# A change to a kernel

A Trainium2 kernel in raw Bass. Each change is traced through the code before it is run; then its result is given, and at the end why.

## The inputs

From the reference program:

~~~python
D_MODEL = 1024
BATCH = 1
SEQ = 256
DEPTH = 2
D_MIX = D_MODEL
POOL_WIDTH = D_MIX // 4
POOL_WINDOWS = (2, 4, 8, 16)
POOL_GROUP_DIM = POOL_WIDTH // len(POOL_WINDOWS)
NSA_WIDTH = D_MIX - POOL_WIDTH
N_Q_HEADS = 8
HEAD_DIM = NSA_WIDTH // N_Q_HEADS
N_KV_GROUPS = 2
HEADS_PER_GROUP = N_Q_HEADS // N_KV_GROUPS
KV_WIDTH = N_KV_GROUPS * HEAD_DIM
N_BRANCHES = 3
CMP_STRIDE = 16
CMP_BLOCK = 2 * CMP_STRIDE
SLC_BLOCK = 64
N_SELECT = 16
WINDOW = 512
Q_BLOCK = 128
D_FF = 2816
D_IN = POOL_WIDTH + NSA_WIDTH + 6 * KV_WIDTH + N_BRANCHES * N_Q_HEADS
ALPHA = (2.0 * DEPTH) ** 0.25
BETA = (8.0 * DEPTH) ** -0.25
LN_EPS = 1e-5
NEG_BIG = -1e30
SEL_BIG = 1e30
GRID_W = 64
CTX_LEN = 256
HEAD_DIM_2 = 64
A_Q_HEADS = 8
A_KV_HEADS = 2
B_HEADS = 4
B_KEY_DIM = 128
B_VAL_DIM = 128
HGRN_CHUNK = 32
C_HEADS = 16
NA_ROWS = 8
NA_COLS = 16
CONV_W = 3
ROPE_THETA = 10000.0
EPS = 1e-6
ATTN_SCALE = HEAD_DIM_2 ** -0.5
HGRN_SCALE = B_KEY_DIM ** -0.5
N_EVEN = (DEPTH + 1) // 2
def setup_inputs(seed=0):
    out = dict(first_inputs(seed))
    for name, value in second_inputs(seed + 1).items():
        if name != "x":
            out[name + "_2"] = value
    return out
def setup_inputs(seed=0):
    import zlib
    import numpy as np
    out = dict(_drawn_inputs(seed))
    spreads = {}
    factors = {'pool_scale': 8.0,
     'cmp_pos_k': 57.01,
     'cmp_pos_v': 8.0,
     'even_q_norm_2': 6.966,
     'even_k_norm_2': 8.0,
     'odd_rpb_2': 8.0,
     'ffn_conv_b_2': 4.206}
    for name, (base, spread) in spreads.items():
        noise = np.random.default_rng([zlib.crc32(name.encode()), seed]).standard_normal(out[name].shape)
        drawn = base * np.exp(spread * noise) if base else spread * noise
        out[name] = jnp.asarray(drawn.astype(out[name].dtype))
    for name, factor in factors.items():
        out[name] = (out[name] * factor).astype(out[name].dtype)
    return out
~~~

## The kernel

This version passes the check below. Parts that the changes do not touch are left out, as marked.

~~~python
from contextlib import ExitStack, contextmanager
import numpy as np
import concourse.bass as bass
from concourse import mybir
class Buffers:
    pass
class Conv:
    def __init__(self, tap, bias):
        self.tap, self.bias = tap, bias
F32 = mybir.dt.float32
F32R = mybir.dt.float32r
ALU = mybir.AluOpType
ACT = mybir.ActivationFunctionType
AX = mybir.AxisListType
ds = bass.ds
P = 128
D = 1024
FT = D // P
S = 256
# ... lines 20 to 23 left out
NF = D_FF // P
# ... lines 25 to 35 left out
KVW = NG * HD
# ... lines 37 to 72 left out
def shape_constants():
# ... lines 74 to 85 left out
    for g, w in enumerate(POOL_WINDOWS):
# ... lines 87 to 99 left out
    for n, h in enumerate(LEVELS):
# ... lines 101 to 105 left out
        if 2 * h <= SUB:
            for d, pairs in enumerate((same & (u % (2 * h) < h) & late, same & (u % (2 * h) >= h) & ~late)):
# ... lines 108 to 161 left out
def params_phase(nc, k, w, ahead):
    names = ["ahead_in", "zeroed", "c_zeroed", "rows_in", "consts_in", "turned", "x_in", "x_turned", "x_used", "par_ready"]
    with ExitStack() as ctx:
# ... lines 165 to 173 left out
        with phase(nc, names) as (block, s):
# ... lines 175 to 208 left out
            def _(act):
# ... lines 210 to 219 left out
                for n, name in enumerate(("c", "c_ctx")):
                    act.activation(k.c_pad[:, :, n], k.par[:, PAR[name]:PAR[name] + FT], ACT.Silu)
# ... lines 222 to 230 left out
def ln_vector(dve, k, s, t, par_g, par_b):
# ... lines 232 to 243 left out
    for f in (2, 3, 6, 7):
        dve.wait_ge(s["ln_turned"], f // 2 + 1)
        dve.tensor_scalar(k.x_T[:, f, 0:S], turned(k, f), par_g(f), par_b(f), ALU.mult, ALU.add)
def ln_scalar(act, k, s, t, par_g, par_b):
    for tt in range(TT):
# ... lines 249 to 251 left out
        act.activation(t.z[:, tt, BANK:D], k.ps[:, 2 * tt + 1, :], ACT.Identity, bias=t.shift[:, tt:tt + 1],
                       scale=t.rstd[:, tt:tt + 1]).then_inc(s["z1_ready"], 1)
    for f in (0, 1, 4, 5):
        act.wait_ge(s["ln_turned"], f // 2 + 1)
        act.activation(k.x_T[:, f, 0:S], turned(k, f), ACT.Identity, bias=par_b(f), scale=par_g(f))
# ... lines 257 to 266 left out
def ln_buffers(nc, ctx):
    def sb(name, shape):
        return ctx.enter_context(nc.sbuf_tensor(f"{name}_{nc.next_id()}", shape, F32))
# ... lines 270 to 282 left out
        made, at = st * TT + tt + 1, 4 * st + 2 * tt
# ... lines 284 to 292 left out
        made, at = st * TT + tt + 1, 4 * st + 2 * tt
# ... lines 294 to 297 left out
def post_add(dve, k, s, gain, cols, st=0, bank=4):
    for f in range(FT):
        dve.wait_ge(s["po_turned"], st * (FT // 2) + f // 2 + 1)
        dve.scalar_tensor_tensor(k.x_T[:, f, cols:cols + S], turned(k, f, bank), gain(f), k.x_T[:, f, cols:cols + S],
                                 ALU.mult, ALU.add)
def post_vector(dve, k, s, t, gain, cols, st=0, bank=4):
    post_scale(dve, k, s, t, st)
    post_add(dve, k, s, gain, cols, st, bank)
def first_tiles(nc, ctx):
    got = Buffers()
    got.gu = [ctx.enter_context(nc.sbuf_tensor(f"w_gu{n}_{nc.next_id()}", [P, 2, FT, P], F32)) for n in range(2)]
    got.dn = [ctx.enter_context(nc.sbuf_tensor(f"w_dn{n}_{nc.next_id()}", [P, D], F32)) for n in range(2)]
    return got
def first_loads(tiles, w_gate, w_up, w_down):
    got = []
    for n in range(2):
# ... lines 314 to 320 stand in the diff
    PAIRS = (NF - 8) // 2
# ... lines 322 to 334 stand in the diff
        h_lo = [sb(f"h_lo{n}", [P, S], F32R) for n in range(2)]
        cv = [sb(f"conv{n}", [P, 2, S]) for n in range(2)] if conv else None
        wm = sb("w_mod", [P, 2, MODG, MODW]) if mod else None
        cst = sb("mod_c", [P, MODROWS]) if mod else None
        mod_rows = sb("mod_rows", [P, 2, MODW]) if mod else None
# ... lines 340 to 347 stand in the diff
                if mod:
                    turn(0, True)
                with eng.Fori(0, PAIRS) as j:
                    for n in range(2):
                        step(j * 2 + (4 + n), n, None)
                    if mod:
                        turn(j + 1, False)
                for t in range(NF - 4, NF):
                    step(t, t % 2, t)
            @block.sync
            def _(sp):
                def load_gu(i, n):
                    sp.dma_start(wgu[n][:, 0, :, :], w_gate[i]).then_inc(gu_in[n], 16)
# ... lines 361 to 369 left out
                        load_dn(n, n)
                with sp.Fori(0, NF // 2 - 1) as j:
                    for n in range(2):
                        sp.wait_ge(s["gu_split"], j * 2 + n + 1)
                        load_gu(j * 2 + (n + 2), n)
                        sp.wait_ge(s["dn_split"], j * 2 + n + 1)
                        load_dn(j * 2 + (n + 2), n)
                if reloads:
                    sp.wait_ge(s["gu_split"], NF)
                    sp.wait_ge(s["dn_split"], NF)
                load_ahead(sp, s, ahead)
            @block.tensor
            def _(pe):
# ... lines 383 to 393 stand in the diff
                            if p == 0:
                                pe.wait_ge(s["w_hi"], a + 1)
                            if p == 1:
                                pe.wait_ge(s["gate0_split"] if a == 0 else s["gu_split"], 1)
# ... lines 398 to 406 stand in the diff
                    for tt in range(TT):
                        for c in range(2):
                            for p, (h, wt) in enumerate(((h_hi, dn_hi), (h_hi, dn_lo), (h_lo, dn_hi))):
                                last = pe.matmul(k.ps[:, 2 * tt + c, :], h[n][:, tt * P:(tt + 1) * P], wt[n][:, c * BANK:(c + 1) * BANK],
                                                 start=(first and p == 0), stop=(end and p == 2), skip_group_check=True)
                        if end:
                            last.then_inc(s["tile_done"], 1)
                    if not end:
                        last.then_inc(s["down_done"], 1)
                def mod_turn(f, first):
                    pe.wait_ge(s["c_staged"], f + 1)
                    for half in range(2):
                        pe.wait_ge(s[f"wm{half}_in"], f * 16 + 16)
                        for j in range(MODG):
                            last = pe.matmul(k.ps[j * MODROWS:(j + 1) * MODROWS, 6 + half, 0:MODW], cst[:, :], wm[:, half, j, :],
                                             start=first, stop=False, skip_group_check=True)
                        last.then_inc(s["mod_done"], 1)
                def mod_to_columns():
                    pe.wait_ge(s["mod_kept"], 2)
                    for half in range(2):
                        for i in range(MODT):
# ... lines 428 to 435 stand in the diff
                        gate_up(t, n)
                    if mod and fixed == NF - 3:
                        mod_to_columns()
                    if fixed is None or fixed >= 1:
                        down(t - 1, 1 - n, first=(fixed == 1 and not ln))
                if ln:
                    for tt in range(TT):
                        for f in range(FT):
                            pe.matmul(k.ps[:, 2 * tt + f // 4, f % 4 * P:(f % 4 + 1) * P], k.x_T[:, f, tt * P:(tt + 1) * P],
                                      k.alpha[:, :], start=(f % 4 == 0), stop=False, skip_group_check=True)
                tiles(pe, step, mod_turn)
                down(LAST, LAST % 2, end=True)
                turn_tensor(pe, k, s, t_ln.z, s["ln_turned"] if ln else s["po_turned"])
            @block.scalar
            def _(act):
                def hi_gu(t, n, a, fixed):
                    if a == 0:
                        act.wait_ge(gu_in[n], 16 * (fixed - n) + 32 if fixed is not None else (t - n) * 16 + 32)
                    act.activation(gu_hi[n][:, a, :, :], wgu[n][:, a, :, :], ACT.Copy).then_inc(s["w_hi"], 1)
                def hi_dn(t, n, fixed):
                    act.wait_ge(dn_in[n], 8 * (fixed - n) + 16 if fixed is not None else (t - n) * 8 + 16)
                    act.activation(dn_hi[n][:, :], wdn[n][:, :], ACT.Copy).then_inc(s["w_hi"], 1)
# ... lines 458 to 469 stand in the diff
                            act.wait_ge(s["mod_done"], t - (3 - half))
                            load_mod((t - 2) // 2, half)
                    if mod and fixed == NF - 4:
                        act.wait_ge(s["mod_done"], 2 * FT)
                        for half in range(2):
                            act.activation(mod_rows[:, half, :], k.ps[:, 6 + half, 0:MODW], ACT.Copy).then_inc(s["mod_kept"], 1)
                    if more_gu:
                        hi_gu(t + 2, n, 0, None if fixed is None else fixed + 2)
                    if conv is not None:
# ... lines 479 to 484 stand in the diff
                    if more_dn:
                        act.wait_ge(s["down_done"], t)
                        hi_dn(t + 1, 1 - n, None if fixed is None else fixed + 1)
                def load_mod(f, half):
                    act.dma_start(wm[:, half, :, :].rearrange("p j n -> p (j n)"), mod[0](f, half)).then_inc(s[f"wm{half}_in"], 16)
                if mod:
                    for half in range(2):
                        load_mod(0, half)
                for n in range(2):
                    hi_gu(n, n, 0, n)
                    hi_gu(n, n, 1, n)
                for n in range(2):
                    hi_dn(n, n, n)
# ... lines 498 to 503 left out
            def _(pool):
                for f in range(FT):
                    pool.wait_ge(s["x_hi"], f + 1)
                    pool.tensor_tensor(x_lo[:, f, :], src(f), x_hi[:, f, :].bitcast(F32), ALU.subtract).then_inc(s["x_lo"], 1)
# ... lines 508 to 511 left out
                        pool.tensor_copy(cst[:, :].unsqueeze(1), k.c_pad[:, ds(j + 1, 1), :]).then_inc(s["c_staged"], 1)
            @block.vector
            def _(dve):
                def lo_gu(n, a, made, first=False):
                    dve.wait_ge(s["w_hi"], made)
                    last = dve.tensor_tensor(gu_lo[n][:, a, :, :], wgu[n][:, a, :, :], gu_hi[n][:, a, :, :].bitcast(F32), ALU.subtract)
                    if a == 1:
                        last.then_inc(s["gu_split"], 1)
                    if first:
                        last.then_inc(s["gate0_split"], 1)
                def lo_dn(n, made):
                    dve.wait_ge(s["w_hi"], made)
                    dve.tensor_tensor(dn_lo[n][:, :], wdn[n][:, :], dn_hi[n][:, :].bitcast(F32), ALU.subtract).then_inc(s["dn_split"], 1)
                def step(t, n, fixed):
# ... lines 526 to 543 stand in the diff
                        dve.wait_ge(s["act_done"], t + 1)
                        dve.tensor_tensor(hid[n][:, :], sil[n][:, :], cv[n][:, 0, :], ALU.mult).then_inc(s["h_full"], 1)
                    if more_gu:
                        lo_gu(n, 1, made + 2)
                    dve.wait_ge(s["h_hi"], t + 1)
                    dve.tensor_tensor(h_lo[n][:, :], hid[n][:, :], h_hi[n][:, :].bitcast(F32), ALU.subtract).then_inc(s["h_ready"], 1)
                    if more_dn:
                        lo_dn(1 - n, made + (3 if more_gu else 1))
                    if mod and fixed == NF - 2:
                        dve.wait_ge(s["mod_turned"], 1)
                        for half in range(2):
                            dve.tensor_tensor(mod[1](half), k.ps[:, 6 + half, 0:MODW].rearrange("p (i j s) -> p j i s", i=MODT, j=MODG)[:, :, :, 0:2],
                                              mod[2](half), ALU.add)
                for f in range(FT):
                    dve.tensor_copy(x_hi[:, f, :], src(f)).then_inc(s["x_hi"], 1)
# ... lines 559 to 568 left out
def ffn_both_phase(nc, k, b, w_gate, w_up, w_down, conv, gains, loaded, ahead):
    names = ["gu0_in", "gu1_in", "dn0_in", "dn1_in", "x_hi", "x_lo_early", "x_lo_late", "w_hi", "gate0_split", "gu_split", "dn_split", "gu_done",
             "mid_ready", "mid_step", "act_done", "h_full", "h_hi", "h_ready", "down_done", "pair0_in", "pair1_in", "pair_hi", "pair_lo", "pair_done",
# ... lines 572 to 576 left out
    T = S + CTX
    with ExitStack() as ctx:
        def sb(name, shape, dt=F32):
            return ctx.enter_context(nc.sbuf_tensor(f"{name}_{nc.next_id()}", shape, dt))
        x_hi = nc.alloc_sbuf_tensor_at(f"both_x_hi_{nc.next_id()}", [P, FT, T], F32R, offset=b.y_at)
        x_lo = nc.alloc_sbuf_tensor_at(f"both_x_lo_{nc.next_id()}", [P, FT, T], F32R, offset=b.h_at)
        ctx_hid = b.bias[:, :, :, :].rearrange("p h j c -> p (h j c)")[:, 0:NF * CTX].rearrange("p (i t) -> p i t", t=CTX)
        wgu, wdn = loaded.gu, loaded.dn
        gu_hi = [sb(f"gu_hi{n}", [P, 2, FT, P], F32R) for n in range(2)]
        gu_lo = [sb(f"gu_lo{n}", [P, 2, FT, P], F32R) for n in range(2)]
        dn_hi = [sb(f"dn_hi{n}", [P, D], F32R) for n in range(2)]
        dn_lo = [sb(f"dn_lo{n}", [P, D], F32R) for n in range(2)]
        sil = [sb(f"silu{n}", [P, T]) for n in range(2)]
        hid = [sb(f"hid{n}", [P, S]) for n in range(2)]
# ... lines 591 to 594 left out
        cv = [sb(f"conv{n}", [P, 2, 2, S]) for n in range(2)]
        t_ln = ln_buffers(nc, ctx)
        with phase(nc, names) as (block, s):
            gu_in, dn_in, pair_in = ([s[f"{x}0_in"], s[f"{x}1_in"]] for x in ("gu", "dn", "pair"))
            def gu(n, a):
                return k.ps[:, 4 + 2 * n + a, :]
            def streams(n, a):
                return gu(n, a).rearrange("p (s t) -> p s t", s=2)
# ... lines 603 to 613 left out
            def _(sp):
# ... lines 615 to 617 left out
                with sp.Fori(0, NF // 2 - 1) as j:
                    for n in range(2):
                        i = j * 2 + (n + 2)
                        sp.wait_ge(s["gu_split"], j * 2 + n + 1)
                        sp.dma_start(wgu[n][:, 0, :, :], w_gate[i]).then_inc(gu_in[n], 16)
                        sp.dma_start(wgu[n][:, 1, :, :], w_up[i]).then_inc(gu_in[n], 16)
                        sp.wait_ge(s["dn_split"], j * 2 + n + 1)
                        sp.dma_start(wdn[n][:, :], w_down[i]).then_inc(dn_in[n], 16)
                for i in range(NF // 2):
                    if i < 2:
                        sp.wait_ge(s["gu_split"], NF - 1 + i)
# ... lines 629 to 631 left out
                sp.wait_ge(s["gu_done"], NF)
                load_ahead(sp, s, ahead)
            @block.tensor
            def _(pe):
                def gate_up(t, n):
                    pe.wait_ge(s["gu_split"], t + 1)
                    for a in range(2):
                        for f in range(FT):
                            for p, (wt, x) in enumerate(((gu_hi, x_hi), (gu_hi, x_lo), (gu_lo, x_hi))):
                                last = pe.matmul(gu(n, a), wt[n][:, a, f, :], x[:, f, :], start=(f == 0 and p == 0), stop=(f == FT - 1 and p == 2))
                    last.then_inc(s["gu_done"], 1)
                def first_gate_up():
                    for p, (wt, x) in enumerate(((gu_hi, x_hi), (gu_lo, x_hi), (gu_hi, x_lo))):
                        for a in range(2):
                            if p == 0:
                                pe.wait_ge(s["w_hi"], a + 1)
                            if p == 1:
                                pe.wait_ge(s["gate0_split"] if a == 0 else s["gu_split"], 1)
                            for f in range(FT):
                                if a == 0 and p == 0:
                                    pe.wait_ge(s["x_hi"], f + 1)
                                if a == 0 and p == 2:
                                    pe.wait_ge(s["x_lo_early"] if f < HF else s["x_lo_late"], f % HF + 1)
                                last = pe.matmul(gu(0, a), wt[0][:, a, f, :], x[:, f, :], start=(f == 0 and p == 0),
                                                 stop=(f == FT - 1 and p == 2), skip_group_check=True)
                    last.then_inc(s["gu_done"], 1)
                def down(t, n, first=False, end=False):
                    pe.wait_ge(s["dn_split"], t + 1)
                    pe.wait_ge(s["h_ready"], t + 1)
                    for tt in range(TT):
                        for c in range(2):
                            for p, (h, wt) in enumerate(((h_hi, dn_hi), (h_hi, dn_lo), (h_lo, dn_hi))):
                                last = pe.matmul(k.ps[:, 2 * tt + c, :], h[n][:, tt * P:(tt + 1) * P], wt[n][:, c * BANK:(c + 1) * BANK],
                                                 start=(first and p == 0), stop=(end and p == 2), skip_group_check=True)
# ... lines 666 to 669 left out
                def step(t, n, fixed):
                    if fixed is None or fixed >= 2:
                        pe.wait_ge(s["h_full"], t - 1)
# ... lines 673 to 676 left out
                    if fixed is None or fixed >= 1:
                        down(t - 1, 1 - n, first=(fixed == 1))
                def down_pair(i):
                    n, end = i % 2, i == NF // 2 - 1
                    pe.wait_ge(s["pair_lo"], i + 1)
                    for tt in range(TT):
                        for a in range(2):
                            for c in range(2):
                                for p, (h, wt) in enumerate(((ch_hi, gu_hi), (ch_hi, gu_lo), (ch_lo, gu_hi))):
                                    last = pe.matmul(k.ps[:, 4 + 2 * tt + c, :], h[n][:, a, tt * P:(tt + 1) * P],
                                                     pair(wt, n)[:, a, c * BANK:(c + 1) * BANK], start=(i == 0 and a == 0 and p == 0),
                                                     stop=(end and a == 1 and p == 2), skip_group_check=True)
# ... lines 689 to 694 left out
                pe.wait_ge(s["h_full"], NF)
# ... lines 696 to 703 left out
            def _(act):
                def hi_gu(t, n, a, fixed):
                    if a == 0:
                        act.wait_ge(gu_in[n], 16 * (fixed - n) + 32 if fixed is not None else (t - n) * 16 + 32)
                    act.activation(gu_hi[n][:, a, :, :], wgu[n][:, a, :, :], ACT.Copy).then_inc(s["w_hi"], 1)
                def hi_dn(t, n, fixed):
                    act.wait_ge(dn_in[n], 8 * (fixed - n) + 16 if fixed is not None else (t - n) * 8 + 16)
                    act.activation(dn_hi[n][:, :], wdn[n][:, :], ACT.Copy).then_inc(s["w_hi"], 1)
                def hi_pair(i):
# ... lines 713 to 716 left out
                    for a in range(2):
                        act.activation(pair(gu_hi, n)[:, a, :], pair(wgu, n)[:, a, :], ACT.Copy).then_inc(s["pair_hi"], 1)
                    act.activation(ch_hi[n][:, :, :], ctx_hid[:, 2 * i:2 * i + 2, :], ACT.Copy).then_inc(s["pair_hi"], 1)
                def step(t, n, fixed):
                    more_gu = fixed is None or fixed + 2 <= LAST
                    more_dn = fixed is None or 1 <= fixed < LAST
                    act.wait_ge(s["gu_done"], t + 1)
                    for a in range(2):
                        act.activation(cv[n][:, a, :, :].rearrange("p s t -> p (s t)"), gu(n, a), ACT.Identity, bias=conv.bias(t, a),
                                       scale=conv.tap(1, t, a)).then_inc(s["mid_ready"], 1)
                    if more_gu:
                        hi_gu(t + 2, n, 0, None if fixed is None else fixed + 2)
                    act.wait_ge(s["mid_step"], t * 4 + 4)
                    act.activation(sil[n][:, :], cv[n][:, 1, :, :].rearrange("p s t -> p (s t)"), ACT.Silu).then_inc(s["act_done"], 1)
                    if more_gu:
                        hi_gu(t + 2, n, 1, None if fixed is None else fixed + 2)
                    act.wait_ge(s["h_full"], t + 1)
                    act.activation(h_hi[n][:, :], hid[n][:, :], ACT.Copy).then_inc(s["h_hi"], 1)
                    if more_dn:
                        act.wait_ge(s["down_done"], t)
                        hi_dn(t + 1, 1 - n, None if fixed is None else fixed + 1)
                    if fixed is not None and fixed >= NF - 2:
# ... lines 739 to 750 left out
            def _(pool):
                for f in range(HF):
                    pool.wait_ge(s["x_hi"], f + 1)
                    pool.tensor_tensor(x_lo[:, f, :], b.h_T[:, f, :], x_hi[:, f, :].bitcast(F32), ALU.subtract).then_inc(s["x_lo_early"], 1)
            @block.vector
            def _(dve):
                def lo_gu(n, a, made, first=False):
                    dve.wait_ge(s["w_hi"], made)
                    last = dve.tensor_tensor(gu_lo[n][:, a, :, :], wgu[n][:, a, :, :], gu_hi[n][:, a, :, :].bitcast(F32), ALU.subtract)
                    if a == 1:
                        last.then_inc(s["gu_split"], 1)
                    if first:
                        last.then_inc(s["gate0_split"], 1)
                def lo_dn(n, made):
                    dve.wait_ge(s["w_hi"], made)
                    dve.tensor_tensor(dn_lo[n][:, :], wdn[n][:, :], dn_hi[n][:, :].bitcast(F32), ALU.subtract).then_inc(s["dn_split"], 1)
                def lo_pair(i):
                    n = i % 2
                    for a in range(2):
                        dve.wait_ge(s["pair_hi"], 3 * i + a + 1)
                        dve.tensor_tensor(pair(gu_lo, n)[:, a, :], pair(wgu, n)[:, a, :], pair(gu_hi, n)[:, a, :].bitcast(F32), ALU.subtract)
# ... lines 772 to 774 left out
                def step(t, n, fixed):
# ... lines 776 to 778 left out
                    dve.wait_ge(s["mid_ready"], t * 2 + 2)
                    for a in range(2):
                        dve.scalar_tensor_tensor(cv[n][:, a, :, 1:S], streams(n, a)[:, :, 0:S - 1], conv.tap(0, t, a),
                                                 cv[n][:, a, :, 1:S], ALU.mult, ALU.add).then_inc(s["mid_step"], 1)
                    for a in range(2):
                        dve.wait_ge(s["mid_step"], t * 4 + (a + 1))
                        dve.scalar_tensor_tensor(cv[n][:, a, :, 0:S - 1], streams(n, a)[:, :, 1:S], conv.tap(2, t, a),
                                                 cv[n][:, a, :, 0:S - 1], ALU.mult, ALU.add).then_inc(s["mid_step"], 1)
                    if more_gu:
                        lo_gu(n, 0, made + 1)
                    dve.wait_ge(s["act_done"], t + 1)
                    dve.tensor_tensor(ctx_hid[:, t:t + 1, :] if fixed is not None else ctx_hid[:, ds(t, 1), :], sil[n][:, S:T].unsqueeze(1),
                                      cv[n][:, 0, 1:2, :], ALU.mult)
                    dve.tensor_tensor(hid[n][:, :], sil[n][:, 0:S], cv[n][:, 0, 0, :], ALU.mult).then_inc(s["h_full"], 1)
# ... lines 793 to 795 left out
                    dve.tensor_tensor(h_lo[n][:, :], hid[n][:, :], h_hi[n][:, :].bitcast(F32), ALU.subtract).then_inc(s["h_ready"], 1)
# ... lines 797 to 800 left out
                for f in range(FT):
                    dve.tensor_copy(x_hi[:, f, :], b.h_T[:, f, :]).then_inc(s["x_hi"], 1)
                for a in range(2):
                    lo_gu(0, a, a + 1, first=(a == 0))
                for f in range(HF, FT):
                    dve.wait_ge(s["x_hi"], f + 1)
                    dve.tensor_tensor(x_lo[:, f, :], b.h_T[:, f, :], x_hi[:, f, :].bitcast(F32), ALU.subtract).then_inc(s["x_lo_late"], 1)
# ... lines 808 to 818 left out
def out_phase(nc, k, chunks, ln=None, post=None, ahead=(), stream=None, raw=None):
    names = ["w0_in", "w1_in", "w2_in", "hi_made", "lo_made", "chunk_done", "ahead_in"] + (LN_SEMS if ln else POST_SEMS)
    LAST = len(chunks) - 1
    SLOTS = 3
    with ExitStack() as ctx:
        def sb(name, shape):
            return ctx.enter_context(nc.sbuf_tensor(f"{name}_{nc.next_id()}", shape, F32R))
        w_hi, w_lo = sb("out_w_hi", [P, SLOTS, D]), sb("out_w_lo", [P, SLOTS, D])
# ... lines 827 to 830 left out
        with phase(nc, names) as (block, s):
# ... lines 832 to 861 left out
            def _(act):
                for n, (y, moving) in enumerate(chunks):
# ... lines 864 to 869 left out
                    act.activation(w_hi[0:rows, m, :], moving, ACT.Copy).then_inc(s["hi_made"], 1)
# ... lines 871 to 875 left out
            def _(dve):
                for n, (y, moving) in enumerate(chunks):
# ... lines 878 to 880 left out
                    dve.tensor_tensor(w_lo[0:rows, m, :], moving, w_hi[0:rows, m, :].bitcast(F32), ALU.subtract).then_inc(s["lo_made"], 1)
# ... lines 882 to 892 left out
def mixer1_project(nc, k, m, w, l):
# ... lines 894 to 896 left out
    with ExitStack() as ctx:
        def sb(name, shape, dt=F32):
            return ctx.enter_context(nc.sbuf_tensor(f"{name}_{nc.next_id()}", shape, dt))
        w_q = sb("w_in_q", [P, FT, NH * HD])
        x_hi, x_lo = sb("mix_x_hi", [P, FT, S], F32R), sb("mix_x_lo", [P, FT, S], F32R)
        w_hi, w_lo = sb("mix_w_hi", [P, 2, FT, KVW], F32R), sb("mix_w_lo", [P, 2, FT, KVW], F32R)
# ... lines 903 to 913 left out
        with phase(nc, names) as (block, s):
# ... lines 915 to 935 left out
            def _(pe):
# ... lines 937 to 992 left out
                for g in range(NG):
                    last = pe.matmul(k.ps[0:NC, 7, g * HD:(g + 1) * HD], hidden[:, 1, g, :], w2[:, 1, :], start=True, stop=True,
                                     skip_group_check=True)
                last.then_inc(s["cmp_done"], 1)
            @block.scalar
            def _(act):
                def hi(i):
                    if i >= 2:
                        piece_used(act, i - 2)
                    act.activation(w_hi[:, i % 2, :, :], piece(i), ACT.Copy).then_inc(s["piece_hi"], 1)
                for f in range(FT):
                    act.activation(x_hi[:, f, :], k.x_T[:, f, 0:S], ACT.Copy).then_inc(s["x_hi"], 1)
# ... lines 1005 to 1034 left out
            def _(dve):
                def lo(i):
                    dve.wait_ge(s["piece_hi"], i + 1)
                    dve.tensor_tensor(w_lo[:, i % 2, :, :], piece(i), w_hi[:, i % 2, :, :].bitcast(F32), ALU.subtract).then_inc(s["piece_lo"], 1)
                for f in range(FT):
                    dve.wait_ge(s["x_hi"], f + 1)
# ... lines 1041 to 1053 left out
                for n in range(2):
                    lo(2 + n)
                    dve.wait_ge(s["feat_done"], n + 1)
                    for g in range(NG):
                        toks = k.ps[0:HD, 4 + n, g * S:(g + 1) * S].rearrange("d (b c) -> d c b", c=STRIDE)
                        for half in range(2):
                            c0 = half * STRIDE
                            dve.tensor_tensor(blocks[:, n, c0:c0 + STRIDE, g, :], toks[:, :, half:half + NC],
                                              pos[:, n, c0:c0 + STRIDE].unsqueeze(2).broadcast_to([HD, STRIDE, NC]),
                                              ALU.add).then_inc(s["blocks_ready"], 1)
# ... lines 1064 to 1068 left out
def mixer1_attend(nc, k, m, w, l):
# ... lines 1070 to 1075 left out
    with ExitStack() as ctx:
        def sb(name, shape):
            return ctx.enter_context(nc.sbuf_tensor(f"{name}_{nc.next_id()}", shape, F32))
# ... lines 1079 to 1087 left out
        with phase(nc, names) as (block, s):
# ... lines 1089 to 1109 left out
            def _(pe):
                with pe.Fori(0, HPG // 2) as j:
                    def compressed(h):
# ... lines 1113 to 1115 left out
                        for u, (g, tt) in enumerate(SET):
                            pe.matmul(c_bank[:, u, :], q_st[:, h, g, tt * P:(tt + 1) * P], m.kc_T[:, g, :], start=True, stop=False,
                                      skip_group_check=True)
                            last = pe.matmul(c_bank[:, u, :], k.ident[:, :], k.cmp_mask[:, tt, :], start=False, stop=True, skip_group_check=True)
                        last.then_inc(s["c_done"], 1)
                    def compressed_turn(h):
                        pe.wait_ge(s["c_ready"], j * 2 + (h + 1))
# ... lines 1123 to 1127 left out
                    def scores(u):
# ... lines 1129 to 1132 left out
                        for b, key in enumerate((m.ks_T, m.kw_T)):
                            pe.matmul(s_bank(u)[:, b, 0:n], q_st[:, u // NS, g, tt * P:(tt + 1) * P], key[:, g, 0:n], start=True, stop=False,
                                      skip_group_check=True)
                            last = pe.matmul(s_bank(u)[:, b, n - P:n], k.ident[:, :], k.causal[:, :], start=False, stop=True,
                                             skip_group_check=True)
# ... lines 1138 to 1172 left out
            def _(dve):
                with dve.Fori(0, HPG // 2) as j:
                    def compressed(h):
# ... lines 1176 to 1182 left out
                        dve.tensor_tensor(ec[:, :, :], ec[:, :, :], rs_c[:, :].unsqueeze(2).broadcast_to([P, NS, NC]),
                                          ALU.mult).then_inc(s["c_ready"], 1)
                    for u in range(NU + 1):
                        if u < NU and u % NS == 0:
                            dve.wait_ge(s["c_done"], j * 2 + (u // NS + 1))
                            dve.tensor_reduce(nmax_c[:, :], c_bank, AX.X, ALU.max, negate=True).then_inc(s["c_max"], 1)
                        if u < NU:
                            n = (UNITS[u][1] + 1) * P
                            dve.wait_ge(s["s_done"], j * NU + (u + 1))
                            dve.tensor_reduce(nmax[:, u % 3, :], s_bank(u)[:, :, 0:n], AX.X, ALU.max, negate=True).then_inc(s["max_ready"], 1)
# ... lines 1193 to 1245 left out
def mixer1(nc, k, w, l, m, ffn_ahead):
    with ExitStack() as ctx:
        def sb(name, shape):
            return ctx.enter_context(nc.sbuf_tensor(f"{name}_{nc.next_id()}", shape, F32))
# ... lines 1250 to 1268 left out
        for at, name, plus in ((1, "pre_mix", 1.0), (2, "post_mix", 0.0), (4, "pre_ffn", 1.0), (5, "post_ffn", 0.0)):
# ... lines 1270 to 1312 left out
def prenorm_phase(nc, k, b, l, ffn, streams, ahead=(), first=False, bias=None):
# ... lines 1314 to 1318 left out
    with ExitStack() as ctx:
        def sb(name, shape):
            return ctx.enter_context(nc.sbuf_tensor(f"{name}_{nc.next_id()}", shape, F32))
# ... lines 1322 to 1324 left out
        with phase(nc, names) as (block, s):
# ... lines 1326 to 1356 left out
            def _(pool):
# ... lines 1358 to 1360 left out
                pool.tensor_tensor(sq[:, 2, :], sq[:, 2, :], sq[:, 3, :], ALU.add).then_inc(s["side_step"], 1)
                pool.wait_ge(s["sq_done"], 5)
                pool.wait_ge(s["side_step"], 1)
                pool.tensor_tensor(sq[:, 2, :], sq[:, 2, :], sq[:, 5, :], ALU.add).then_inc(s["side_step"], 1)
            @block.tensor
            def _(pe):
# ... lines 1367 to 1370 left out
                for tt in range(NT):
                    last = pe.matmul(k.ps[:, 0, tt:tt + 1], sq[:, 6, tt * P:(tt + 1) * P], k.eps[:, 2:3], start=True, stop=True,
                                     skip_group_check=True)
# ... lines 1374 to 1383 left out
            def _(dve):
# ... lines 1385 to 1393 left out
                dve.tensor_tensor(sq[:, 6, :], sq[:, 6, :], sq[:, 2, :], ALU.add).then_inc(s["acc_done"], 1)
# ... lines 1395 to 1414 left out
def gqa_buffers(nc, ctx, w):
    def sb(name, shape):
        return ctx.enter_context(nc.sbuf_tensor(f"{name}_{nc.next_id()}", shape, F32))
# ... lines 1418 to 1430 left out
def gqa_project(nc, k, b, m, hgrn):
# ... lines 1432 to 1434 left out
    with ExitStack() as ctx:
        def sb(name, shape):
            return ctx.enter_context(nc.sbuf_tensor(f"{name}_{nc.next_id()}", shape, F32))
# ... lines 1438 to 1441 left out
        with phase(nc, names) as (block, s):
# ... lines 1443 to 1477 left out
            def _(dve):
                c = Chain(dve, s["step"])
                half = HD2 // 2
                for tt in range(2 * TT):
                    qk = m.qk[:, tt, :].rearrange("p (h d) -> p h d", d=HD2)
                    dve.wait_ge(s["sq_done"], tt + 1)
                    dve.reduce_sum(ss[:, :], sq[:, :].rearrange("p (h d) -> p h d", d=HD2), AX.X).then_inc(s["ss_done"], 1)
# ... lines 1485 to 1505 left out
def gqa_attend(nc, k, b, m, ahead):
# ... lines 1507 to 1512 left out
    with ExitStack() as ctx:
        def sb(name, shape):
            return ctx.enter_context(nc.sbuf_tensor(f"{name}_{nc.next_id()}", shape, F32))
# ... lines 1516 to 1519 left out
        with phase(nc, names) as (block, s):
# ... lines 1521 to 1579 left out
            def _(dve):
# ... lines 1581 to 1588 left out
                for u in range(NU + 1):
                    if u < NU:
                        dve.wait_ge(s["s_done"], u + 1)
                        dve.tensor_reduce(nmax[:, u % 2, :], SC(u), AX.X, ALU.max, negate=True).then_inc(s["max_ready"], 1)
# ... lines 1593 to 1623 left out
def odd_attend(nc, k, b, w, wq, spare, ahead):
# ... lines 1625 to 1632 left out
    with ExitStack() as ctx:
        def sb(name, shape, dt=F32):
            return ctx.enter_context(nc.sbuf_tensor(f"{name}_{nc.next_id()}", shape, dt))
        h_hi, h_lo = sb("odd_h_hi", [P, FT, S + CTX], F32R), sb("odd_h_lo", [P, FT, S + CTX], F32R)
        w_hi, w_lo = (sb(f"odd_w_{x}", [P, 3, FT, 2, P], F32R) for x in ("hi", "lo"))
        T = S + CTX
        q_T = spare[:, 0:2 * S].rearrange("p (a n) -> p a n", a=2)
        k_T = spare[:, 2 * S:2 * S + 2 * T].rearrange("p (a n) -> p a n", a=2)
        at = 2 * S + 2 * T
# ... lines 1642 to 1645 left out
        with phase(nc, names) as (block, s):
# ... lines 1647 to 1744 left out
            def _(dve):
                def split(item, p):
                    dve.wait_ge(s["w_hi"], split_count(item, p))
                    dve.tensor_tensor(w_lo[:, item, :, p % 2, :], wq[p % 2][:, item, :, :], w_hi[:, item, :, p % 2, :].bitcast(F32),
                                      ALU.subtract).then_inc(s["w_lo"], 1)
                def softmax(u):
# ... lines 1751 to 1754 left out
                    dve.tensor_tensor(local, local, bias, ALU.add).then_inc(s["biased"], 1)
                    dve.wait_ge(s["biased"], u + 1)
                    dve.tensor_reduce(nmax[:, :], SC, AX.X, ALU.max, negate=True).then_inc(s["max_ready"], 1)
# ... lines 1758 to 1784 left out
            def _(act):
                def split(item, p):
# ... lines 1787 to 1789 left out
                    act.activation(w_hi[:, item, :, p % 2, :], wq[p % 2][:, item, :, :], ACT.Copy).then_inc(s["w_hi"], 1)
# ... lines 1791 to 1842 left out
def hgrn_buffers(nc, ctx, w):
    def sb(name, shape):
        return ctx.enter_context(nc.sbuf_tensor(f"{name}_{nc.next_id()}", shape, F32))
# ... lines 1846 to 1854 left out
WRING = 3
# ... lines 1856 to 1860 left out
def hgrn_phase(nc, k, b, w, m, ahead):
# ... lines 1862 to 1872 left out
    SLOTS = [(K0, 0), (K0, 1), (K1, 0), (K1, 1), (Q, 0), (Q, 1), (VG01, 0), (VG01, 1), (VG23, 0), (VG23, 1)]
    LAST = BH - 1
    with ExitStack() as ctx:
        def sb(name, shape, dt=F32):
            return ctx.enter_context(nc.sbuf_tensor(f"{name}_{nc.next_id()}", shape, dt))
# ... lines 1878 to 1880 left out
        w_hi, w_lo = sb("hgrn_w_hi", [P, FT, WRING, P], F32R), sb("hgrn_w_lo", [P, FT, WRING, P], F32R)
# ... lines 1882 to 1901 left out
        with phase(nc, names) as (block, s):
# ... lines 1903 to 1944 left out
            def _(pe):
# ... lines 1946 to 1986 left out
                def scores(i, u):
# ... lines 1988 to 2003 left out
                    for i2 in range(2):
                        key, qry = ends(d, 2 * i2 * SUB, SUB)
                        pe.matmul(END_PS[u % 2][key, 0:SUB], kd[:, u % 2, NLV - 2, key], qd[:, u % 2, NLV - 2, qry], start=True, stop=True,
                                  skip_group_check=True)
                    key, qry = ends(d, 0, 2 * SUB)
                    pe.matmul(END_PS[u % 2][key, SUB:3 * SUB], kd[:, u % 2, NLV - 1, key], qd[:, u % 2, NLV - 1, qry], start=True, stop=True,
                              skip_group_check=True).then_inc(s["sc_done"], 1)
                def values(i, u):
# ... lines 2012 to 2018 left out
                    pe.matmul(k.ps[:, O, tt * P:(tt + 1) * P], pr[:, u % 2, :], values_of(i, tt), start=False, stop=False,
                              skip_group_check=True).then_inc(s["pv_done"], 1)
# ... lines 2021 to 2074 left out
            def _(act):
                def split(h, j):
# ... lines 2077 to 2082 left out
                    act.activation(w_hi[:, :, p % WRING, :], wh[:, p % RAWRING, :, :], ACT.Copy).then_inc(s["w_hi"], 1)
# ... lines 2084 to 2108 left out
                def silus(h):
                    act.wait_ge(s["proj_used"], 5 * h + 5)
                    flat_q = q[:, h % 2, :, :].rearrange("p t d -> p (t d)")
                    act.activation(flat_q, flat_q, ACT.Silu).then_inc(s["silu_done"], 1)
                    act.activation(gates_of(h), gates_of(h), ACT.Silu).then_inc(s["silu_done"], 1)
# ... lines 2114 to 2230 left out
            def _(dve):
                def split(h, j):
                    p = 5 * h + j
                    dve.wait_ge(s["w_hi"], p + 1)
                    dve.tensor_tensor(w_lo[:, :, p % WRING, :], wh[:, p % RAWRING, :, :], w_hi[:, :, p % WRING, :].bitcast(F32),
                                      ALU.subtract).then_inc(s["w_lo"], 1)
                def decays(h):
                    for d in range(2):
                        dve.wait_ge(s["ln_step"], 2 * h + d + 1)
                        dve.wait_ge(s["proj_used"], 5 * h + d + 1)
                        dve.scalar_tensor_tensor(keys_of(h, d), z[:, d, :], 0.0, ab[:, d, :], ALU.max, ALU.add).then_inc(s["k_pre"], 1)
# ... lines 2242 to 2270 left out
                def probs(i, u):
# ... lines 2272 to 2278 left out
                    dve.reduce_sum(prc[:, u % 2, :], pm[:, u % 2, :].rearrange("p (n t) -> p t n", t=SUB), AX.X).then_inc(s["p_ready"], 1)
# ... lines 2280 to 2331 left out
def out_both_phase(nc, k, b, l, stream, raw):
    names = ["w0_in", "w1_in", "w2_in", "w3_in", "hi_made", "lo_made"] + POST_SEMS
    SLOTS = OUT_SLOTS
    BEHIND = 3
    with ExitStack() as ctx:
        def sb(name, shape, dt=F32R):
            return ctx.enter_context(nc.sbuf_tensor(f"{name}_{nc.next_id()}", shape, dt))
        w_hi, w_lo = sb("both_w_hi", [P, FT, D]), sb("both_w_lo", [P, FT, D])
# ... lines 2340 to 2343 left out
        with phase(nc, names) as (block, s):
# ... lines 2345 to 2371 left out
            def _(act):
                for n in range(FT):
                    act.activation(y_hi[:, n, :], b.y_T[:, n, :], ACT.Copy)
                    act.wait_ge(s[f"w{n % SLOTS}_in"], n // SLOTS * 16 + 16)
                    act.activation(w_hi[:, n, :], raw[:, n % SLOTS, :], ACT.Copy).then_inc(s["hi_made"], 1)
# ... lines 2377 to 2379 left out
            def _(dve):
                for n in range(FT):
                    dve.wait_ge(s["hi_made"], n + 1)
                    dve.tensor_tensor(y_lo[:, n, :], b.y_T[:, n, :], y_hi[:, n, :].bitcast(F32), ALU.subtract)
                    dve.tensor_tensor(w_lo[:, n, :], raw[:, n % SLOTS, :], w_hi[:, n, :].bitcast(F32), ALU.subtract).then_inc(s["lo_made"], 1)
                for st in range(2):
                    post_vector(dve, k, s, t[st], gain(st), st * S, st, 0)
def second_block(nc, k, w):
    with ExitStack() as ctx:
        def sb(stack, name, shape):
            return stack.enter_context(nc.sbuf_tensor(f"{name}_{nc.next_id()}", shape, F32))
# ... lines 2391 to 2396 left out
        def ffn(l, streams, ahead=()):
            up = w["ffn_w_up_2"][l].rearrange("(f p) (a i n) -> a i p f n", p=P, a=2, n=P)
            weights = up[0], up[1], w["ffn_w_down_2"][l].rearrange("(i p) n -> i p n", p=P)
            conv = Conv(
                tap=lambda n, i, a: k.par[:, ds(i + (conv_col(l, n) + a * NF), 1)],
# ... lines 2402 to 2440 left out
def build(nc, w, out):
    with ExitStack() as ctx:
        def sb(name, shape):
            return ctx.enter_context(nc.sbuf_tensor(f"{name}_{nc.next_id()}", shape, F32))
        k = Buffers()
        k.ps = ctx.enter_context(nc.psum_tensor("ps", [P, 8, BANK], F32))
# ... lines 2447 to 2541 left out
~~~

## The check

Each version is built for the chip and then run in the instruction-level simulator with its race detector on. The run must end, and the outputs must be finite and agree with the reference within bounds. A version can fail by a data race, a semaphore race, a deadlock, NaN or inf, wrong values, a read of memory that it has not written, or a refusal by the build. The simulator fills memory that was never written with NaN and refuses most reads of bytes that still belong to an earlier tile.

## Change 1, to the kernel above

~~~diff
--- before.py
+++ after.py
@@ -314,7 +314,7 @@
         got += [(tiles.gu[n][:, 0, :, :], w_gate[n]), (tiles.gu[n][:, 1, :, :], w_up[n]), (tiles.dn[n][:, :], w_down[n])]
     return got
 def ffn_phase(nc, k, w_gate, w_up, w_down, src, ln=None, conv=None, post=None, mod=None, loaded=None, ahead=(), reloads=False):
-    names = ["gu0_in", "gu1_in", "dn0_in", "dn1_in", "x_hi", "x_lo", "w_hi", "gate0_split", "gu_split", "dn_split", "gu_done", "mid_ready",
+    names = ["gu0_in", "gu1_in", "dn0_in", "dn1_in", "x_hi", "x_lo", "w_hi", "gate0_split", "gu_split", "dn_split", "gu_done", "c_ready", "mid_ready",
              "mid_step", "act_done", "h_full", "h_hi", "h_ready", "down_done", "ahead_in", "wm0_in", "wm1_in", "c_staged", "mod_done", "mod_kept", "mod_turned"]
     names += LN_SEMS if ln else POST_SEMS
     LAST = NF - 1
@@ -322,13 +322,15 @@
     with ExitStack() as ctx:
         def sb(name, shape, dt=F32):
             return ctx.enter_context(nc.sbuf_tensor(f"{name}_{nc.next_id()}", shape, dt))
-        x_hi, x_lo = sb("x_hi", [P, FT, S], F32R), sb("x_lo", [P, FT, S], F32R)
+        x_both = sb("x_hi_lo", [P, FT, 2, S], F32R)
+        x_hi, x_lo = x_both[:, :, 0, :], x_both[:, :, 1, :]
         tiles_in = loaded or first_tiles(nc, ctx)
         wgu, wdn = tiles_in.gu, tiles_in.dn
         gu_hi = [sb(f"gu_hi{n}", [P, 2, FT, P], F32R) for n in range(2)]
         gu_lo = [sb(f"gu_lo{n}", [P, 2, FT, P], F32R) for n in range(2)]
         dn_hi = [sb(f"dn_hi{n}", [P, D], F32R) for n in range(2)]
         dn_lo = [sb(f"dn_lo{n}", [P, D], F32R) for n in range(2)]
+        c = [sb(f"gu_sum{n}", [P, 2, S]) for n in range(2)]
         sil = [sb(f"silu{n}", [P, S]) for n in range(2)]
         hid = [sb(f"hid{n}", [P, S]) for n in range(2)]
         h_hi = [sb(f"h_hi{n}", [P, S], F32R) for n in range(2)]
@@ -340,8 +342,8 @@
         t_ln = ln_buffers(nc, ctx)
         with phase(nc, names) as (block, s):
             gu_in, dn_in = [s["gu0_in"], s["gu1_in"]], [s["dn0_in"], s["dn1_in"]]
-            def gu(n):
-                return k.ps[:, 4 + n, :].rearrange("p (a t) -> p a t", a=2)
+            def gu(a):
+                return k.ps[:, 4 + a, :].rearrange("p (h t) -> p h t", h=2)
             def tiles(eng, step, turn):
                 for t in range(4):
                     step(t, t % 2, t)
@@ -383,11 +385,12 @@
                 def gate_up(t, n):
                     pe.wait_ge(s["gu_split"], t + 1)
                     for a in range(2):
+                        pe.wait_ge(s["c_ready"], t * 2 + (a - 1))
                         for f in range(FT):
-                            for p, (wt, x) in enumerate(((gu_hi, x_hi), (gu_hi, x_lo), (gu_lo, x_hi))):
-                                last = pe.matmul(gu(n)[:, a, :], wt[n][:, a, f, :], x[:, f, :], start=(f == 0 and p == 0),
-                                                 stop=(f == FT - 1 and p == 2), skip_group_check=True)
-                    last.then_inc(s["gu_done"], 1)
+                            pe.matmul(gu(a), gu_hi[n][:, a, f, :], x_both[:, f, :, :], start=(f == 0), stop=False, skip_group_check=True)
+                            last = pe.matmul(gu(a)[:, 0, :], gu_lo[n][:, a, f, :], x_hi[:, f, :], start=False, stop=(f == FT - 1),
+                                             skip_group_check=True)
+                        last.then_inc(s["gu_done"], 1)
                 def first_gate_up():
                     for p, (wt, x) in enumerate(((gu_hi, x_hi), (gu_lo, x_hi), (gu_hi, x_lo))):
                         for a in range(2):
@@ -398,9 +401,10 @@
                             for f in range(FT):
                                 if a == 0 and p != 1:
                                     pe.wait_ge(s["x_hi"] if p == 0 else s["x_lo"], f + 1)
-                                last = pe.matmul(gu(0)[:, a, :], wt[0][:, a, f, :], x[:, f, :], start=(p == 0 and a == 0 and f == 0),
+                                last = pe.matmul(gu(a)[:, p // 2, :], wt[0][:, a, f, :], x[:, f, :], start=(p == 0 and f == 0),
                                                  stop=(f == FT - 1 and p == 2), skip_group_check=True)
-                    last.then_inc(s["gu_done"], 1)
+                            if p == 2:
+                                last.then_inc(s["gu_done"], 1)
                 def down(t, n, first=False, end=False):
                     pe.wait_ge(s["dn_split"], t + 1)
                     pe.wait_ge(s["h_ready"], t + 1)
@@ -428,8 +432,6 @@
                             last = pe.transpose(k.ps[:, 6 + half, i * P:(i + 1) * P], mod_rows[:, half, i * P:(i + 1) * P], k.ident[:, :])
                     last.then_inc(s["mod_turned"], 1)
                 def step(t, n, fixed):
-                    if fixed is None or fixed >= 2:
-                        pe.wait_ge(s["h_full"], t - 1)
                     if fixed == 0:
                         first_gate_up()
                     else:
@@ -458,12 +460,13 @@
                 def step(t, n, fixed):
                     more_gu = fixed is None or fixed + 2 <= LAST
                     more_dn = fixed is None or 1 <= fixed < LAST
-                    act.wait_ge(s["gu_done"], t + 1)
+                    act.wait_ge(s["c_ready"], t * 2 + 1)
                     if conv is None:
-                        act.activation(sil[n][:, :], gu(n)[:, 0, :], ACT.Silu).then_inc(s["act_done"], 1)
+                        act.activation(sil[n][:, :], c[n][:, 0, :], ACT.Silu).then_inc(s["act_done"], 1)
                     else:
                         for a in range(2):
-                            act.activation(cv[n][:, a, :], gu(n)[:, a, :], ACT.Identity, bias=conv.bias(t, a),
+                            act.wait_ge(s["c_ready"], t * 2 + (a + 1))
+                            act.activation(cv[n][:, a, :], c[n][:, a, :], ACT.Identity, bias=conv.bias(t, a),
                                            scale=conv.tap(1, t, a)).then_inc(s["mid_ready"], 1)
                     if mod and fixed is None and n == 0:
                         for half in range(2):
@@ -479,6 +482,7 @@
                         act.wait_ge(s["mid_step"], t * 4 + 4)
                         act.activation(sil[n][:, :], cv[n][:, 1, :], ACT.Silu).then_inc(s["act_done"], 1)
                     if more_gu:
+                        act.wait_ge(s["c_ready"], t * 2 + 2)
                         hi_gu(t + 2, n, 1, None if fixed is None else fixed + 2)
                     act.wait_ge(s["h_full"], t + 1)
                     act.activation(h_hi[n][:, :], hid[n][:, :], ACT.Copy).then_inc(s["h_hi"], 1)
@@ -526,18 +530,21 @@
                     more_gu = fixed is None or fixed + 2 <= LAST
                     more_dn = fixed is None or 1 <= fixed < LAST
                     made = 6 if fixed == 0 else t * 3 + 5
+                    for a in range(2):
+                        dve.wait_ge(s["gu_done"], t * 2 + (a + 1))
+                        dve.tensor_tensor(c[n][:, a, :], gu(a)[:, 0, :], gu(a)[:, 1, :], ALU.add).then_inc(s["c_ready"], 1)
                     if conv is not None:
                         dve.wait_ge(s["mid_ready"], t * 2 + 2)
                         for a in range(2):
-                            dve.scalar_tensor_tensor(cv[n][:, a, 1:S], gu(n)[:, a, 0:S - 1], conv.tap(0, t, a),
+                            dve.scalar_tensor_tensor(cv[n][:, a, 1:S], c[n][:, a, 0:S - 1], conv.tap(0, t, a),
                                                      cv[n][:, a, 1:S], ALU.mult, ALU.add).then_inc(s["mid_step"], 1)
                         for a in range(2):
                             dve.wait_ge(s["mid_step"], t * 4 + (a + 1))
-                            dve.scalar_tensor_tensor(cv[n][:, a, 0:S - 1], gu(n)[:, a, 1:S], conv.tap(2, t, a),
+                            dve.scalar_tensor_tensor(cv[n][:, a, 0:S - 1], c[n][:, a, 1:S], conv.tap(2, t, a),
                                                      cv[n][:, a, 0:S - 1], ALU.mult, ALU.add).then_inc(s["mid_step"], 1)
                     else:
                         dve.wait_ge(s["act_done"], t + 1)
-                        dve.scalar_tensor_tensor(hid[n][:, :], sil[n][:, :], 0.5, gu(n)[:, 1, :], ALU.mult, ALU.mult).then_inc(s["h_full"], 1)
+                        dve.scalar_tensor_tensor(hid[n][:, :], sil[n][:, :], 0.5, c[n][:, 1, :], ALU.mult, ALU.mult).then_inc(s["h_full"], 1)
                     if more_gu:
                         lo_gu(n, 0, made + 1)
                     if conv is not None:
~~~

### Trace

1. The diff in order, without judgement:
 - `names` gains `c_ready`.
 - `x_hi`, `x_lo` become the halves of `x_both` [P, FT, 2, S], F32R.
 - New SBUF `c[0..1]`, each [P, 2, S] fp32.
 - `gu(n)` (bank 4+n, halves = gate/up) becomes `gu(a)` (bank 4+a, halves = partial sums).
 - `gate_up` waits on `c_ready`, streams 512 columns, and increments `gu_done` once per `a`.
 - `first_gate_up` targets half `p // 2` and increments per `a`.
 - PE `step` loses its `h_full` wait.
 - Scalar reads `c[n]` behind `c_ready` waits, and gains a wait before `hi_gu(..., 1)`.
 - Vector adds the halves of each bank into `c[n]`, then reads `c[n]` in both branches.

2. Space and names. `x_both` replaces 2·8·256·4 = 16384 bytes per partition with the same amount. `c` adds 2·2·256·4 = 4096 bytes. The total cannot be formed from the printed lines. The `for c in range(2)` in `down` is local to `down`, so it does not disturb the outer `c` in the scalar and vector closures.

3. PSUM shapes. With S = 256, `x_both[:, f, :, :]` is 512 moving columns and `gu(a)` is 512 fp32, exactly one 2 KiB bank. Banks 4 and 5 hold gate and up. `down` uses 0 to 3 and `mod_turn` uses 6 and 7, so there is no overlap.

4. Do the written bits work in `gate_up`? At f=0 the `start=True` matmul clears the whole bank and writes both halves. `gu_lo` × `x_hi` then adds into half 0 with `start=False`, and later f add to both. The sum of halves is hi·hi + lo·hi + hi·lo, the old three products.

5. Do they work in `first_gate_up`? p=0 starts at f=0 in bank 4+a and fills half 0. p=1 has `p // 2` = 0 and adds there. p=2 goes to half 1 with `start=False`; the bits were cleared by the p=0 start, so f=0 overwrites and f=1..7 add. Both banks are started separately. Correct.

6. `gu_done` and bank reuse. Tile t yields counts 2t+1 and 2t+2, which vector awaits as `t * 2 + (a + 1)`. PE must not restart bank 4+a until the add of tile t-1 is finished, whose `c_ready` is 2(t-1)+a+1 = 2t+a-1, the printed wait. For t=1: 1, 2. For t=10: 19, 20. For t=21 (LAST, NF=22): 41, 42. The counts fit.

7. What did the removed `pe.wait_ge(s["h_full"], t - 1)` protect? It protected the reuse of bank 4+n after tile t-2 was read. The new waits cover bank 4+a. PE reads `h_hi` and `h_lo` only in `down`, still behind `h_ready`, and their overwrite still follows the `down_done` waits on scalar. Nothing else went with it.

8. Weight overwrite. `hi_gu(t+2, n, 0)` rewrites `gu_hi[n][:, 0]` after scalar's `c_ready` ≥ 2t+1, which implies `gu_done` ≥ 2t+1, so gate's reads are over. `hi_gu(..., 1)` has the added wait at 2t+2. Vector's `lo_gu` runs after its own `gu_done` waits of both values. Closed by those lines.

9. Is there a cycle? At PE step t, `gate_up(t)` needs the adds of tile t-1. Vector reaches them after step t-2, whose `lo_dn` needs scalar's `hi_dn(t-1)`, which needs `down_done` ≥ t-2, that is `down(t-3)`. PE has already issued `down(t-2)` at step t-1. No cycle. The final `turn_tensor` follows `down(LAST)`, which needs `h_ready` = 22, later than all adds.

10. Operands of the new add: `gu(a)[:, 0, :]` and `gu(a)[:, 1, :]` are both tensors in PSUM. The Trainium skill's page "PSUM — Partial Sum Buffer" states that a VectorE instruction may take at most one tensor input from PSUM, and that a second is read as zeros with no error reported. On the chip the hi·lo product would be lost silently. Whether the builder refuses this is not shown in any printed line; the printed passing instructions always pair a PSUM operand with an SBUF one. This stays an open fault, H if checked, otherwise possibly a small value error.

11. Who writes `c[n]` before each read, conv branch? Scalar waits `c_ready` ≥ 2t+1, then 2t+2, before its two activations and `mid_ready`. Vector waits `mid_ready` ≥ 2t+2 before it reads `c[n][:, a, ...]`. That implies both of its own adds completed. Ordered.

12. Non-conv branch. Vector issues the a=1 add into `c[n][:, 1, :]`, raising `c_ready` to 2t+2. Next comes `dve.wait_ge(s["act_done"], t + 1)`, then `scalar_tensor_tensor(hid[n], sil[n], 0.5, c[n][:, 1, :], ...)`. What does `act_done` prove? Scalar's Silu ran after `act.wait_ge(s["c_ready"], t * 2 + 1)`, only the a=0 add. For t=0: `c_ready` ≥ 1, Silu of `c[0][:, 0, :]`, `act_done` = 1. Nothing there requires `c_ready` = 2.

13. Does another line close it? Scalar's wait for `t * 2 + 2` stands after the Silu, so it lies outside `act_done`'s history. No vector instruction or `c_ready` wait lies between the add and the read. Queue order on the vector engine is not enough: the Trainium skill, in "VectorE: DVE Perf Modes", says the DRAIN does not make a same-engine read-after-write safe and measures stale data. The kernel's own style agrees: `dve.wait_ge(s["mid_step"], ...)` and `dve.wait_ge(s["biased"], u + 1)` stand before reads of the engine's own results. Before the change this operand was `gu(n)[:, 1, :]`, written by PE and covered by `gu_done` through `act_done`.

14. Reuse of `c[n]` at t+2: scalar's reads are covered by `act_done` or `mid_ready`, and vector's own read of tile t precedes `h_full`, `h_hi` and its `h_hi` wait. Closed.

15. Weighing. The unordered write and read of `c[n][:, 1, :]` exist at every tile of a call with `conv=None`, from t=0, on every schedule. The calls themselves are left out, but `conv=None` is the default and the branch is maintained. The two-PSUM add would come first only if the builder checks it, which nothing shown establishes. The forecast is a data race on `c[n][:, 1, :]`, with a build refusal as the main alternative.

Verdict before the run: it fails with a data race (chance of passing: 7 in 100).

### Result

The version was refused by the build.

~~~text
AssertionError: tensor_tensor: in0 and in1 cannot both be in PSUM; an instruction reads at most one non-scalar input from PSUM (copy one to SBUF first)
  line 517, in ffn_phase: @block.vector
  line 571, in _: tiles(dve, step, lambda f, first: None)
  line 349, in tiles: step(t, t % 2, t)
  line 535, in step: dve.tensor_tensor(c[n][:, a, :], gu(a)[:, 0, :], gu(a)[:, 1, :], ALU.add).then_inc(s["c_ready"], 1)
~~~

## Trying a fix

Step 10 found the refused operands: in0 and in1 are `gu(a)[:, 0, :]` and `gu(a)[:, 1, :]`, halves of one PSUM bank. A reduction over the halves takes the bank as one input. Step 12's `c[n][:, 1, :]` read also needs a `c_ready` wait at 2t+2.

~~~diff
--- before.py
+++ after.py
@@ -533,5 +533,5 @@
                     for a in range(2):
                         dve.wait_ge(s["gu_done"], t * 2 + (a + 1))
-                        dve.tensor_tensor(c[n][:, a, :], gu(a)[:, 0, :], gu(a)[:, 1, :], ALU.add).then_inc(s["c_ready"], 1)
+                        dve.reduce_sum(c[n][:, a, :], k.ps[:, 4 + a, :].rearrange("p (h t) -> p t h", t=S), AX.X).then_inc(s["c_ready"], 1)
                     if conv is not None:
                         dve.wait_ge(s["mid_ready"], t * 2 + 2)
@@ -545,4 +545,5 @@
                     else:
                         dve.wait_ge(s["act_done"], t + 1)
+                        dve.wait_ge(s["c_ready"], t * 2 + 2)
                         dve.scalar_tensor_tensor(hid[n][:, :], sil[n][:, :], 0.5, c[n][:, 1, :], ALU.mult, ALU.mult).then_inc(s["h_full"], 1)
                     if more_gu:
~~~

The reduction reads [P, 256, 2] from one bank as a single tensor input and writes [P, 256], the same sum; `prc` is made by the same form of call. `c_ready` still rises once per `a`, so every printed count stands. The new wait asks for 2t+2, which the vector queue has already issued, so it cannot deadlock. The remaining risks are the 4096 bytes of `c` and the left-out lines of the phase. Chance of passing: 85 in 100.

The patched version passed the check.

The run confirms that the build accepts one PSUM input and that the sums agree; the patched version was not run on a chip. The reduction cures the refusal and gives up no part of the change. The added `c_ready` wait was not tested alone, so no run shows its need or the race it answers; both rest on the reasoning of steps 12 and 13. Copying one half to SBUF first, as the message offers, was another repair, at the cost of an instruction and its wait.

## Why change 1 failed

The builder's assertion states the deciding rule: one instruction reads at most one non-scalar input from PSUM. The Trainium skill's PSUM page gives the same limit for VectorE. Before the change, the printed vector instructions of this phase that read `gu(n)` paired it with SBUF operands such as `sil[n]` or `cv[n]`, so they kept to the limit.

On a chip. The build refuses this version, so no program exists and nothing reaches a chip.

The trace in hindsight. Step 10 found the operand pair and cited the right rule, then left it as "an open fault, H if checked, otherwise possibly a small value error". Step 15 ranked it second because "nothing shown establishes" a build check. What was assumed is that a stated operand limit might go unchecked. The described check lists a refusal by the build among the ways to fail, and the build comes before any run. The add stands outside both branches, so every call of the phase meets it. No line printed before the run shows that the builder asserts the limit, but these points were a reason to rank the add above a race that needs a running program.

The race of steps 12 and 13 is sound reasoning from the printed lines, but no run showed it: the refused version never ran, and the patched version waits for `c_ready` at `t * 2 + 2` before that read. Step 11 is right that the conv branch needs no such wait. The recounted numbers of steps 2, 6 and 9 hold.

To carry over. For each VectorE instruction that a change adds or whose operands it moves, count the tensor inputs that lie in PSUM, leaving out pointer scalars; a sum of two partial results in PSUM is one such case. Two of them break a stated operand rule that this builder asserts, and that refusal ranks ahead of any race in the same code.
